# A change to a kernel

A Trainium2 kernel in raw Bass. Each change is traced through the code before it is run; then its result is given, and at the end why.

## The inputs

From the reference program:

~~~python
D_MODEL = 1024
BATCH = 1
SEQ = 512
DEPTH = 1
DEC_BATCH = 1
DEC_SEQ = 64
PAST_LEN = 512
CHUNK = 64
N_META = 16
HEAD_DIM = 64
A_HEADS = 4
B_HEADS = 8
A_WIDTH = A_HEADS * 2 * HEAD_DIM
B_WIDTH = B_HEADS * HEAD_DIM
MIX_WIDTH = A_WIDTH + B_WIDTH
QKV_WIDTH = 3 * MIX_WIDTH
ROT_DIM = HEAD_DIM // 4
ROPE_THETA = 500000.0
Q_BLOCK = 128
N_KEYS = 128
N_EXPERTS = N_KEYS * N_KEYS
PEER_HEADS = 8
PEER_TOPK = 16
D_KEY = 256
TOKEN_BLOCK = 256
EPS = 1e-6
NEG_BIG = -1e30
kernel_name = 'hybrid_diffattn_stickbreak_peer_stream'
_drawn_inputs = setup_inputs
def setup_inputs(seed: int = 0) -> dict:
    key = jax.random.key(seed)
    ks = jax.random.split(key, 19)
    nrm = lambda k, shape, scale=1.0: jax.random.normal(k, shape, jnp.float32) * scale
    t_cache = N_META + PAST_LEN
    return {
        'x_prompt': nrm(ks[0], (BATCH, SEQ, D_MODEL)),
        'x_sample': nrm(ks[1], (DEC_BATCH, DEC_SEQ, D_MODEL)),
        'cache_a_k': nrm(ks[2], (DEPTH, DEC_BATCH, t_cache, A_HEADS, 2 * HEAD_DIM)),
        'cache_a_v': nrm(ks[3], (DEPTH, DEC_BATCH, t_cache, A_HEADS, 2 * HEAD_DIM)),
        'cache_b_k': nrm(ks[4], (DEPTH, DEC_BATCH, t_cache, B_HEADS, HEAD_DIM)),
        'cache_b_v': nrm(ks[5], (DEPTH, DEC_BATCH, t_cache, B_HEADS, HEAD_DIM)),
        'meta_tokens': nrm(ks[6], (N_META, D_MODEL)),
        'g_attn': 1.0 + nrm(ks[7], (DEPTH, D_MODEL), 0.02),
        'w_qkv': nrm(ks[8], (DEPTH, D_MODEL, QKV_WIDTH), D_MODEL ** -0.5),
        'diff_lambda': nrm(ks[9], (DEPTH, 4, HEAD_DIM), 0.1),
        'a_norm_g': 1.0 + nrm(ks[10], (DEPTH, 2 * HEAD_DIM), 0.02),
        'b_norm_g': 1.0 + nrm(ks[11], (DEPTH, HEAD_DIM), 0.02),
        'w_o': nrm(ks[12], (DEPTH, MIX_WIDTH, D_MODEL), MIX_WIDTH ** -0.5),
        'g_ffn': 1.0 + nrm(ks[13], (DEPTH, D_MODEL), 0.02),
        'w_peer_q': nrm(ks[14], (DEPTH, D_MODEL, PEER_HEADS * D_KEY), D_MODEL ** -0.5),
        'peer_sub_keys': nrm(ks[15], (DEPTH, 2, N_KEYS, D_KEY // 2), (D_KEY // 2) ** -0.5),
        'peer_u': nrm(ks[16], (DEPTH, N_EXPERTS, D_MODEL), D_MODEL ** -0.5),
        'peer_v': nrm(ks[17], (DEPTH, N_EXPERTS, D_MODEL), PEER_HEADS ** -0.5),
        'g_final': 1.0 + nrm(ks[18], (D_MODEL,), 0.02),
    }
def setup_inputs(seed=0):
    import zlib
    import numpy as np
    out = dict(_drawn_inputs(seed))
    spreads = {}
    factors = {'diff_lambda': 3.393,
     'a_norm_g': 3.286,
     'b_norm_g': 3.03,
     'g_ffn': 8.462,
     'g_final': 8.307}
    for name, (base, spread) in spreads.items():
        noise = np.random.default_rng([zlib.crc32(name.encode()), seed]).standard_normal(out[name].shape)
        drawn = base * np.exp(spread * noise) if base else spread * noise
        out[name] = __import__('jax').numpy.asarray(drawn.astype(out[name].dtype))
    for name, factor in factors.items():
        out[name] = (out[name] * factor).astype(out[name].dtype)
    return out
~~~

## The kernel

This version passes the check below. Parts that the changes do not touch are left out, as marked.

~~~python
from contextlib import ExitStack
import numpy as np
import concourse.bass as bass
from concourse import mybir
F32 = mybir.dt.float32
F32R = mybir.dt.float32r
U32 = mybir.dt.uint32
ALU = mybir.AluOpType
ACT = mybir.ActivationFunctionType
AX_X = mybir.AxisListType.X
P = 128
D = 1024
KC = D // P
N_META, SEQ, DEC, PAST = 16, 512, 64, 512
HD = 64
AH, BH = 4, 8
KP = N_META + SEQ
T = KP + DEC
TQ = SEQ + DEC
HQ = TQ // 2
HT = T // 2
CHUNK = 64
EPS = 1e-6
LAM_INIT = 0.2
SCALE = HD ** -0.5
NEG = -1e30
LOWEST = -3.0e38
N_QKV, N_WO, N_PQ = 24, 8, 16
B_WO = N_QKV
B_PQ = B_WO + N_WO
# ... lines 31 to 37 stand in the diff
ND = 384
NG_A, NG_B = 128, 64
HEADS, TOPK = 8, 16
PAIRS = HEADS * TOPK
RT_A, RT_B, RT_D0, RT_D1, RT_D2 = 0, 1, 2, 3, 4
RT_TOK = [(ND, NG_A), (ND + NG_A, NG_B), (0, P), (P, P), (2 * P, P)]
RT_HEADS = [HEADS, HEADS // 2, HEADS, HEADS, HEADS]
EARLY = (RT_A, RT_D0, RT_D1)
N_CAND = 112
D2_EARLY = 6
# ... lines 48 to 95 left out
N_HEADS = AH + BH
# ... lines 97 to 99 left out
K_ROWS = [128, 128, 128, 128, 80]
# ... lines 101 to 109 left out
U_COLS = [336, 416, 400, 512]
LOG_BUFS = [2, 1, 1, 1]
# ... lines 112 to 117 left out
A_AT = 5
FIRST_BANK = [0, 2, 4]
NA = 4 * AH
# ... lines 121 to 125 left out
def mean_tile(c):
    return A_AT + 4 * c + 5
# ... lines 128 to 133 left out
def bass_hybrid_step(nc, x_t, consts, tables, gains, lam_p, cache_k, cache_v, cache_vt, w_tiles, sub_keys,
                     u_rows, v_rows, g_rows, y_out, kv_out):
# ... lines 136 to 138 left out
    with ExitStack() as ctx:
        base = [16512]
        def at(name, shape, dt, off):
            return nc.alloc_sbuf_tensor_at(name, shape, dt, offset=off)
# ... lines 143 to 167 left out
        region = base[0]
        assert region <= 229344 - 121472
        off = region
        qkv = at("qkv", [P, 24, T], F32, off)
# ... lines 172 to 180 left out
        k_cache = at("k_cache", [P, 8, T], F32, off)
        wo_hi = at("wo_hi", [P, KC, T], F32R, region)
# ... lines 183 to 189 left out
        ntmp = at("ntmp", [P, 2, T], F32, norm_off + 4 * T * 4)
        sq_sum = at("sq_sum", [P, T], F32, norm_off + 3 * T * 4)
        n1_off = region + 24 * T * 4
        nsq1 = at("nsq1", [P, 2, T], F32, n1_off)
        sq_sum1 = at("sq_sum1", [P, T], F32, n1_off + 2 * T * 4)
        nrs1 = at("nrs1", [P, 8], F32, n1_off + 3 * T * 4)
        off = m0_off
        log_hi, log_lo = [], []
        for u in range(4):
            for part, name in ((log_hi, "log_hi"), (log_lo, "log_lo")):
# ... lines 200 to 205 stand in the diff
        w_two = at("w_two", [P, HD], F32, xh_off + 10752 + 2 * T * 4)
        r_rot = at("r_rot", [HD, T], F32, xh_off + 10752 + 2 * T * 4 + 256)
        t_abs = [at(f"t_abs{k}", [P, 512], F32, xh_off + 2048 * k) for k in range(4)]
        prob = at("prob", [P, PROBS, 512], F32, xh_off + 10752)
        md_hi = at("md_hi", [P, KC, ND], F32R, region)
        md_lo = at("md_lo", [P, KC, ND], F32R, region + KC * ND * 4)
        ring_off = [region + 2 * KC * ND * 4 + 4096 * k for k in range(3)] + [m0_off + 4096 * k for k in range(4)]
        ring = [at(f"ring{k}", [P, D], F32, ring_off[k]) for k in range(RING_V)]
        raw_u = [raw[:, 0], raw[:, 1]] + [at(f"raw{k}", [P, KC, P], F32, m0_off + 8192 + 4096 * (k - 2))[:] for k in (2, 3)]
        mq_hi = at("mq_hi", [P, KC, TQ], F32R, m0_off)
# ... lines 216 to 218 left out
        sc_off = region + 36864
# ... lines 220 to 270 left out
        g_in = [at("g_in0", [P, N_GB, GL_TILES, GB_TOK], F32, sc_off),
                at("g_in1", [P, N_GB, GL_TILES, GB_TOK], F32, region)]
# ... lines 273 to 280 left out
        ps = ctx.enter_context(nc.psum_tensor("ps", [P, 8, 512], F32))
# ... lines 282 to 290 left out
        tables_in, caches_in, va_cache_in = sem("tables_in"), sem("caches_in"), sem("va_cache_in")
        rot_in, rot_back = sem("rot_in"), sem("rot_back")
# ... lines 293 to 299 left out
        nm_sq, nm_sum, nm_ln, nm_fac = sem("nm_sq"), sem("nm_sum"), sem("nm_ln"), sem("nm_fac")
        nm_x, nm_hi, nm_lo = sem("nm_x"), sem("nm_hi"), sem("nm_lo")
        factor1_ready = sem("factor1_ready")
        vt_done, vt_taken = sem("vt_done"), sem("vt_taken")
        rope_step, rope_done = sem("rope_step"), sem("rope_done")
        lam_in_s = sem("lam_in_s")
        samples_copied = sem("samples_copied")
# ... lines 307 to 311 left out
        a_step, a_w, a_t, a_wt, a_o, a_out = (sem("a_step"), sem("a_w"), sem("a_t"), sem("a_wt"), sem("a_o"),
                                              sem("a_out"))
        ak_stored, bkv_stored = sem("ak_stored"), sem("bkv_stored")
        av_stored = [sem(f"av_stored{h}") for h in range(AH)]
# ... lines 316 to 332 left out
        v_hi_ready, v_ready = sem("v_hi_ready"), sem("v_ready")
        act_in_s = [sem(f"act_in{k}") for k in range(3)]
        g_in_s = [sem("g_in0"), sem("g_in1")]
        b_sum, b_folded = sem("b_sum"), sem("b_folded")
        h_in, fin_step = sem("h_in"), sem("fin_step")
        y_sum, y_sq, y_std, y_rs, y_ready = sem("y_sum"), sem("y_sq"), sem("y_std"), sem("y_rs"), sem("y_ready")
        y_stored = sem("y_stored")
        block = ctx.enter_context(nc.Block())
        MULT, ADD, SUB = ALU.mult, ALU.add, ALU.subtract
        def merged(c):
# ... lines 343 to 348 stand in the diff
            return SAMPLED.index(w) + 1
        def a_rows(s):
            return [N_META, N_META + 2 * P, N_META + 3 * P, KP][s % 4], [2 * P, P, P, HD][s % 4]
        def groups_of(i, lag):
            g0 = G_PER * (i - G_AT - lag)
            return [g for g in range(g0, g0 + G_PER) if 0 <= g < N_GRP]
        ring_slots, last_use, landings = [], [None] * RING_V, [0] * RING_V
        for op in range(N_OPS):
            k = op % RING_U if op < RING_AT else (op - RING_AT) % RING_V
            landings[k] += 1
# ... lines 359 to 373 left out
        def _(sp):
# ... lines 375 to 379 left out
            def load_tile(n):
                sp.wait_ge(w_split, n + 1)
                w = QKV_TILES[n] if n < N_QKV else n
# ... lines 383 to 387 left out
            def move_out(p):
                w = QKV_TILES[p]
# ... lines 390 to 394 left out
                if w < 8:
                    h = w - 4
                    if h:
                        sp.wait_ge(rot_back, 64 * h)
                    for t, c in enumerate((h, 4 + h)):
                        for m in range(2):
                            o, r = 32 * t + 16 * m, HD * m
                            sp.dma_start(r_own[o:o + 16, :], qkv[r:r + 16, c, :]).then_inc(rot_in, 16)
                            sp.dma_start(r_rot[o:o + 8, :], qkv[r + 8:r + 16, c, :]).then_inc(rot_in, 16)
                            sp.dma_start(r_rot[o + 8:o + 16, :], qkv[r:r + 8, c, :]).then_inc(rot_in, 16)
                    sp.wait_ge(rope_done, h + 1)
                    for t, c in enumerate((h, 4 + h)):
                        for m in range(2):
                            o, r = 32 * t + 16 * m, HD * m
                            sp.dma_start(qkv[r:r + 16, c, :], r_own[o:o + 16, :]).then_inc(rot_back, 16)
                elif w < 12:
                    sp.dma_start(kv_out[1][:, w - 8, :], qkv[:, w, :]).then_inc(av_stored[w - 8], 16)
                else:
                    sp.dma_start(kv_out[w // 4 - 2][:, w % 4, :], qkv[:, w, :]).then_inc(bkv_stored, 16)
            for n in range(1, N_QKV + 2):
# ... lines 415 to 417 left out
            move_out(N_QKV - 2)
            move_out(N_QKV - 1)
            load_tile(N_QKV + 2)
# ... lines 421 to 426 left out
            for n in range(N_QKV + 3, B_U + 2):
# ... lines 428 to 438 left out
            def load_v(i):
                if i < 4:
                    sp.wait_ge(hot_used, N_GRP)
                elif i < V_SLOTS:
# ... lines 443 to 518 left out
        def _(pool):
            pool.wait_ge(x_in[KC - 1], 16)
            pool.dma_start(lam_in[:], lam_p.partition_broadcast(P)).then_inc(lam_in_s, 16)
            pool.dma_start(tab[:], tables).then_inc(tables_in, 16)
            pool.dma_start(k_cache[:, :, 0:KP], cache_k).then_inc(caches_in, 16)
            pool.dma_start(vs_t[:, :, 0:N_META], cache_vt).then_inc(caches_in, 16)
            pool.dma_start(vb_cache[:], cache_v[:, :, 512:1024]).then_inc(caches_in, 16)
            pool.wait_ge(norm_sems["n1"]["sq"], KC)
            pool.wait_ge(norm_sems["n1"]["lo"], KC)
            pool.dma_start(va_cache[:], cache_v[:, :, 0:512]).then_inc(va_cache_in, 16)
# ... lines 529 to 542 stand in the diff
            pool.dma_start(subk[:], sub_keys).then_inc(subk_in, 16)
            pool.wait_ge(norm_sems["n2"]["lo"], KC)
            pool.dma_start(g_bc[:], g_rows[0, :].partition_broadcast(P)).then_inc(bc_in, 16)
            for s, (table, blk, k) in enumerate(OPS):
                if s == 0:
                    pool.wait_ge(idx_ready, 1)
                if s == N_UA:
                    pool.wait_ge(idx_ready, 2)
                slot, _, before = ring_slots[s]
                if before is not None:
# ... lines 553 to 559 left out
        def _(pe):
# ... lines 561 to 593 left out
            def turn_values(n, c, tail):
                w = (8 if c < 4 else 16) + c
                pe.wait_ge(free_qkv, evicted(w))
                if c or tail:
                    pe.wait_ge(vt_taken, 2 * c + tail)
                if n > A_AT:
                    pe.wait_ge(nm_ln, 2 * len([j for j in range(AH) if mean_tile(j) < n + tail]))
                    pe.wait_ge(a_prob, a_maps(min(NA, n - A_AT)))
                if not tail:
                    for kt in range(4):
                        mm = nc.tensor.transpose(ps[:, 5, kt * P:(kt + 1) * P], qkv[:, w, kt * P:(kt + 1) * P], ident)
                else:
                    pe.wait_ge(caches_in, 48)
                    pe.wait_ge(samples_copied, samples_upto(w))
                    nc.tensor.transpose(ps[0:80, 5, 0:P], qkv[:, w, 512:T], ident)
                    mm = nc.tensor.transpose(ps[0:80, 5, P:2 * P], vs_t[:, c, :], ident)
                mm.then_inc(vt_done, 1)
            def a_scores(s):
# ... lines 612 to 616 left out
                pe.wait_ge(rot_back, 64 * h + 64)
                if kind == 2:
                    pe.wait_ge(vt_taken, 2 * len([n for n in V_COLS if n < A_AT + s]))
                if kind == 2 and h >= 1:
                    pe.wait_ge(nm_ln, 2 * h)
                if kind == 3:
                    pe.wait_ge(caches_in, 48)
                    pe.wait_ge(samples_copied, samples_upto(4 + h))
                for i, o, w in A_SUB[kind]:
                    for b0 in range(0, w, 512):
                        n = min(512, w - b0)
                        for m in range(2):
                            r = slice(HD * m, HD * m + HD)
                            if kind < 3:
                                dst = ps[:, 2 + 2 * m + b0 // 512, o:o + n]
                                q, k = qkv[r, h, N_META + P * i:N_META + P * (i + 1)], qkv[r, 4 + h, b0:b0 + n]
                            else:
                                dst = ps[r, 2 + b0 // 512, 0:n]
                                q, k = qkv[r, h, KP:T], k_cache[r, h, b0:b0 + n]
# ... lines 636 to 638 left out
            def a_turn(s):
                kind, main = s % 4, A_MAIN[s % 4]
                pe.wait_ge(a_w, s + 1)
                if s:
                    pe.wait_ge(a_wt, s)
                    pe.wait_ge(a_out, s)
                    pe.wait_ge(nm_ln, 2 * len([c for c in range(AH) if mean_tile(c) <= A_AT + s]))
# ... lines 646 to 661 left out
            def a_values(s):
# ... lines 663 to 665 left out
                pe.wait_ge(vt_taken, 2 * h + 2)
# ... lines 667 to 682 left out
            def means(c, bank, tail):
                pe.wait_ge(nm_sq, c + 1)
                for b, o, n in ((bank, 0, 512), (tail, 512, TQ - 512)):
                    if c < AH:
                        mm = nc.tensor.matmul(ps[:, b, 0:n], ones, qkv[:, c, o:o + n], start=True, stop=True)
                    else:
                        for r in (0, HD):
                            mm = nc.tensor.matmul(ps[r:r + HD, b, 0:n], ones[r:r + HD, 0:HD], qkv[r:r + HD, c, o:o + n],
                                                  start=True, stop=True)
                mm.then_inc(nm_sum, 1)
            def b_means(c, half):
                if half == 0:
                    pe.wait_ge(nm_sq, c + 1)
                else:
                    pe.wait_ge(nm_ln, 2 * c + 1)
                o = HQ * half
                for r in (0, HD):
                    mm = nc.tensor.matmul(ps[r:r + HD, 7, HD:HD + HQ], ones[r:r + HD, 0:HD], qkv[r:r + HD, c, o:o + HQ],
                                          start=True, stop=True)
                mm.then_inc(nm_sum, 1)
            def qk(h, kind, kt, dst, start):
                r, c = 64 * (h % 2), h // 2
                rows = K_ROWS[kt]
                if kind == "p":
                    k = qkv[r:r + 64, 16 + c, kt * P:kt * P + rows]
                    q = qkv[r:r + 64, 12 + c, N_META + Q_FROM[kt]:KP]
                else:
                    k = k_cache[r:r + 64, 4 + c, kt * P:kt * P + rows]
                    q = qkv[r:r + 64, 12 + c, KP:T]
                return nc.tensor.matmul(dst, k, q, start=start, stop=True, skip_group_check=True)
            def b_add(idx, lhs, rhs, rows, o, n):
                return nc.tensor.matmul(ps[0:rows, bank_of(idx), o:o + n], lhs, rhs, start=False, stop=True,
                                        skip_group_check=True)
            def b_logits(first):
                pair = (first, first + 1)
                for g, (kind, kt, o, n) in enumerate(GROUPS[b_at(first)[1]]):
                    for idx in pair:
                        qk(b_at(idx)[0], kind, kt, ps[0:K_ROWS[kt], bank_of(idx), o:o + n], g == 0)
                for idx in pair:
                    u = b_at(idx)[1]
                    if u == 0:
                        mm = b_add(idx, ident_r[0:80, 0:80], negm_r[0:80, 0:80], 80, 256, 80)
                    else:
                        for _, kt, o, n in GROUPS[u]:
                            nm, m0 = (P - 16, 16) if kt == 0 else (P, 0)
                            mm = b_add(idx, ident_r[:], negm_r[:, m0:m0 + nm], P, o, nm)
                    mm.then_inc(b_z, 1)
            def b_sums(idx):
# ... lines 731 to 739 stand in the diff
                            b_add(idx, ones_r[0:r2, :], rhs, P, 0, 64 * k2)
                        b_add(idx, tri_r[:], logs(lg, 0, P, 0, 256), P, 0, 256)
# ... lines 742 to 748 stand in the diff
                                b_add(idx, ones_r[0:r2, :], logs(lg, v, r2, at_k, n - c), P, o + c, n - c)
                            v, at_k = P_AT[kt]
                            mm = b_add(idx, tri_r[:], logs(lg, v, P, at_k, n), P, o, n)
                mm.then_inc(b_cum, 1)
            def b_values(first):
                pair = (first, first + 1)
                u = b_at(first)[1]
                pe.wait_ge(b_prob, first + 2)
                if first == 0:
                    pe.wait_ge(vt_taken, 16)
                    pe.wait_ge(a_out, NA)
                if u == 0 and first >= 8:
                    pe.wait_ge(b_out, first // 8)
                for g, (kind, kt, o, n) in enumerate(GROUPS[u]):
                    rows = K_ROWS[kt]
                    for idx in pair:
# ... lines 765 to 769 left out
                        else:
                            v = v_nat[0:rows, kt, vc:vc + 64]
                            dst, start = ps[r:r + 64, 6, Q_FROM[kt]:512], kt == 4
                        mm = nc.tensor.matmul(dst, v, prob[0:rows, idx % PROBS, o:o + n], start=start, stop=True,
                                              skip_group_check=True)
                        if g == len(GROUPS[u]) - 1:
                            mm.then_inc(b_av, 1)
            def projection(n):
                def ready(h):
                    if n >= 3:
# ... lines 780 to 785 stand in the diff
                    if n == 2 and i == 23:
                        pe.wait_ge(norm_sems["n1"]["rs"], 2)
                        spread("n1", 6, T, 1, lambda b, m: nrs1[0:m, b:b + 1].broadcast_to((m, P)))
                    if i == 3 and 0 <= n - A_AT - 1 < NA:
                        a_turn(n - A_AT - 1)
                    if i == 10 and 0 <= n - A_AT < NA:
                        a_scores(n - A_AT)
                    if i in (16, 42) and n in V_COLS:
                        turn_values(n, V_COLS[n], i // 42)
                    if i == 28 and 0 <= n - A_AT - 1 < NA:
                        a_values(n - A_AT - 1)
                    for c in range(AH):
                        if i == 22 and n == mean_tile(c):
# ... lines 799 to 816 stand in the diff
                     chunk=split_of("n1") if n == 0 else None, beside=beside)
            pe.wait_ge(consts_in, 32)
            for n in range(N_QKV):
                projection(n)
            for j in range(2, N_BP + B_LAG + 1):
                for c in range(AH, KC - 2):
                    if j == 4 * (c - AH) + 9:
                        b_means(c, 0)
                if j < N_BP:
                    if j == 3:
                        pe.wait_ge(free_qkv, 2 * N_QKV)
                        pe.wait_ge(samples_copied, len(SAMPLED))
                    if j >= 3:
                        pe.wait_ge(b_prob, 2 * j - 4)
                        b_logits(2 * j)
                for c in range(AH, KC - 2):
                    if j == 4 * (c - AH) + 10:
# ... lines 834 to 853 left out
            pe.wait_ge(nm_ln, 2 * KC - 2)
# ... lines 855 to 976 left out
        def _(act):
            def hi_part(n, slot, k):
                act.wait_ge(raw_in[slot], k * 16)
                act.wait_ge(half_done, n * 2 + 2)
                nc.scalar.copy(w_hi[:, slot], raw[:, slot]).then_inc(hi_ready, 1)
            nc.scalar.preload_act_table_set("sqrt_and_others")
            act.wait_ge(consts_in, 32)
            n1 = norm_sems["n1"]
            for c in range(KC):
                act.wait_ge(x_in[c], 16)
                nc.scalar.mul(m0_hi[:, c, :], xh[:, c, :], gn[:, G_ATTN + c:G_ATTN + c + 1]).then_inc(n1["hi"], 1)
                if c == 1:
                    hi_part(0, 0, 1)
            for c in range(KC):
                if c >= 2:
                    act.wait_ge(n1["added"], c - 1)
# ... lines 993 to 998 stand in the diff
                                     scale=1.0 / D).then_inc(n1["std"], 1)
            nc.scalar.preload_act_table_set("natural_log_exp_and_others")
            def take_values(c, tail):
                act.wait_ge(vt_done, 2 * c + tail + 1)
                if not tail:
                    dst, src = v_nat[:, 0:4, P * c:P * c + P], ps[:, 5, 0:512]
                else:
                    dst, src = v_nat[0:80, 4:6, P * c:P * c + P], ps[0:80, 5, 0:2 * P]
                nc.scalar.copy(dst, src.rearrange("p (k c) -> p k c", c=P)).then_inc(vt_taken, 1)
# ... lines 1008 to 1033 left out
            def a_given(s):
# ... lines 1035 to 1037 left out
                nc.scalar.copy(qkv[:, 8 + s // 4, q0:q0 + n], ps[:, 7, 256:256 + n]).then_inc(a_out, 1)
            def nm_square(c):
                if c < AH:
                    act.wait_ge(a_out, 4 * c + 4)
                else:
                    act.wait_ge(b_out, c - AH + 1)
                    act.wait_ge(ak_stored, 16 * AH)
                nc.scalar.square(qkv[:, c, 0:TQ], merged(c)).then_inc(nm_sq, 1)
            def nm_log(c, src, o, n):
                nc.scalar.activation(qkv[:, c, o:o + n], src, ACT.Ln, bias=eps,
                                     scale=1.0 / (P if c < AH else HD)).then_inc(nm_ln, 1)
            def nm_logs(c, bank, tail):
                act.wait_ge(nm_sum, c + 1 if c < AH else c + 3)
# ... lines 1051 to 1055 left out
            def nm_factor(c):
                act.wait_ge(nm_ln, 2 * c + 2)
                nc.scalar.activation(qkv[:, c, 0:TQ], qkv[:, c, 0:TQ], ACT.Exp, scale=-0.5).then_inc(nm_fac, 1)
# ... lines 1059 to 1061 left out
            def b_units(j):
                pair = (2 * j, 2 * j + 1)
                units = UNITS[j % 4]
                for idx in pair:
                    act.wait_ge(b_z, idx + 1)
                    if idx >= 4:
                        act.wait_ge(b_lo, idx - 3)
                    for rows, o, n in units:
                        e = nc.scalar.activation(t_abs[idx % 4][0:rows, o:o + n], ps[0:rows, bank_of(idx), o:o + n], ACT.Abs)
                    e.then_inc(b_abs, 1)
                for idx in pair:
                    act.wait_ge(b_abs, idx + 1)
                    for rows, o, n in units:
                        t = t_abs[idx % 4][0:rows, o:o + n]
                        e = nc.scalar.activation(t, t, ACT.Exp, scale=-1.0)
                    e.then_inc(b_exp, 1)
                for idx in pair:
                    act.wait_ge(b_exp, idx + 1)
                    for rows, o, n in units:
                        t = t_abs[idx % 4][0:rows, o:o + n]
# ... lines 1082 to 1088 stand in the diff
                    nc.scalar.copy(ident_r[:], ident)
                    nc.scalar.copy(negm_r[:], negm).then_inc(b_consts, 1)
                if n == 3:
                    act.wait_ge(lam_step, 2)
                    nc.scalar.activation(lam[:, 2:4], lam[:, 0:2], ACT.Exp).then_inc(lam_exp, 1)
                s = n - A_AT
                if 0 <= s - 1 < NA:
                    a_turned(s - 1)
                if n in V_COLS:
# ... lines 1098 to 1103 stand in the diff
                        nm_factor(c)
                    if n == mean_tile(c) + 1:
                        nm_high(c)
                if 0 <= s - 1 < NA:
                    a_given(s - 1)
                for c in range(AH):
                    if n == mean_tile(c) - 1:
# ... lines 1111 to 1118 stand in the diff
                        act.wait_ge(b_cum, idx + 1)
                        if idx >= PROBS:
                            act.wait_ge(b_av, idx - PROBS + 1)
                        for rows, o, n in UNITS[b_at(idx)[1]]:
                            e = nc.scalar.activation(prob[0:rows, idx % PROBS, o:o + n], ps[0:rows, bank_of(idx), o:o + n],
                                                     ACT.Exp)
                        e.then_inc(b_prob, 1)
                if j == N_BP + 1:
                    nm_logs(KC - 2, 4, 5)
                for c in range(AH, KC - 2):
# ... lines 1129 to 1136 stand in the diff
                    b_units(j)
# ... lines 1138 to 1143 stand in the diff
            nm_square(KC - 1)
            nm_high(KC - 2)
            nm_logs(KC - 1, 4, 5)
            nm_factor(KC - 1)
            nm_high(KC - 1)
            def residual_highs(c):
                x = xh[:, c, N_META:T]
                nc.scalar.mul(mq_hi[:, c], x, gn[:, G_FFN + c:G_FFN + c + 1]).then_inc(mq_hi_done, 1)
                if c >= 2:
                    act.wait_ge(norm_sems["n2"]["added"], c - 1)
                nc.scalar.square(nsq[:, c % 2, 0:TQ], x).then_inc(norm_sems["n2"]["sq"], 1)
            for u in range(N_WO):
                if u >= 1:
                    hi_part(B_WO + u + 1, (u + 1) % 2, (B_WO + u + 1) // 2 + 1)
# ... lines 1158 to 1169 left out
            for u in range(N_PQ):
                n = B_PQ + u
                hi_part(n + 1, (u + 1) % 2, (n + 1) // 2 + 1)
# ... lines 1173 to 1287 left out
        def _(dve):
            TT, TS = nc.vector.tensor_tensor, nc.vector.tensor_scalar
            def lo_part(n, slot, src=None):
                dve.wait_ge(hi_ready, n + 1)
                TT(w_lo[:, slot], raw[:, slot] if src is None else src, w_hi[:, slot].bitcast(F32), SUB).then_inc(w_split, 1)
# ... lines 1293 to 1299 left out
            def lambdas():
                dve.wait_ge(lam_in_s, 16)
                lp = lam_in[:].rearrange("p (a b d) -> p a b d", a=2, b=2)
                TT(lp[:, :, 0, :], lp[:, :, 0, :], lp[:, :, 1, :], MULT).then_inc(lam_step, 1)
                dve.wait_ge(lam_step, 1)
                nc.vector.tensor_reduce(lam[:, 0:2], lp[:, :, 0, :], AX_X, ADD).then_inc(lam_step, 1)
                dve.wait_ge(lam_exp, 1)
                TT(lam[:, 4:5], lam[:, 3:4], lam[:, 2:3], SUB).then_inc(lam_step, 1)
                dve.wait_ge(lam_step, 3)
                TS(lam[:, 5:6], lam[:, 4:5], -LAM_INIT, None, ADD).then_inc(lam_step, 1)
                TS(gn[:, G_A:G_A + 1], gn[:, G_A:G_A + 1], 1.0 - LAM_INIT, None, MULT).then_inc(lam_step, 1)
                dve.wait_ge(lam_step, 5)
                nc.vector.memset(lam[0:HD, 6:7], 1.0)
                nc.vector.tensor_copy(lam[HD:P, 6:7], lam[HD:P, 5:6]).then_inc(lam_step, 1)
                dve.wait_ge(lam_step, 6)
            dve.wait_ge(consts_in, 32)
            n1 = norm_sems["n1"]
            for c in range(KC):
                dve.wait_ge(n1["hi"], c + 1)
                nc.vector.scalar_tensor_tensor(m0_lo[:, c, :], xh[:, c, :], gn[:, G_ATTN + c:G_ATTN + c + 1],
                                               m0_hi[:, c, :].bitcast(F32), MULT, SUB).then_inc(n1["lo"], 1)
                if c == 1:
                    lo_part(0, 0)
            for c in range(1, KC):
# ... lines 1324 to 1333 stand in the diff
            k_step = 0
            def a_step_done(ins):
                nonlocal k_step
                ins.then_inc(a_step, 1)
                k_step += 1
                dve.wait_ge(a_step, k_step)
            def a_greatest(s):
                dve.wait_ge(a_s, 2 * s + 2)
                if s % 4 == 3:
                    nc.vector.tensor_reduce(stat[:, 0:1], psf[:, 1024:1024 + T], AX_X, ALU.max, negate=True).then_inc(a_neg, 1)
                    return
                for _, o, w in A_SUB[s % 4]:
                    e0 = o + w
                    if w > 512:
                        nc.vector.memset(ps_maps[0:CHUNK, :, e0 - CHUNK:512], NEG)
                        last = nc.vector.memset(ps_maps[0:CHUNK, :, 512:e0], NEG)
                    else:
                        last = nc.vector.memset(ps_maps[0:CHUNK, :, e0 - CHUNK:e0], NEG)
                a_step_done(last)
                for t, (_, o, w) in enumerate(A_SUB[s % 4]):
                    last = nc.vector.tensor_reduce(stat[:, 2 * t:2 * t + 2], ps_maps[:, :, o:o + w], AX_X, ALU.max, negate=True)
                last.then_inc(a_neg, 1)
            def a_combine(s):
                kind = s % 4
                n, subs = A_MAPS[kind], A_SUB[kind]
                dve.wait_ge(a_prob, a_maps(s + 1))
                a_step_done(nc.vector.reciprocal(stat[:, 8:8 + n], stat[:, 4:4 + n]))
                if kind == 3:
                    TS(w_two[:], two, stat[:, 8:9], lam[:, 6:7], MULT, MULT).then_inc(a_w, 1)
                    return
                for t, (_, o, w) in enumerate(subs):
                    TS(stat[:, 12 + t:13 + t], stat[:, 9 + 2 * t:10 + 2 * t], lam[:, 5:6], None, MULT)
                    last = TS(p_a[:, 0, o:o + w], p_a[:, 0, o:o + w], stat[:, 8 + 2 * t:9 + 2 * t], None, MULT)
                a_step_done(last)
                for t, (_, o, w) in enumerate(subs):
                    last = nc.vector.scalar_tensor_tensor(p_a[:, 0, o:o + w], p_a[:, 1, o:o + w], stat[:, 12 + t:13 + t],
                                                          p_a[:, 0, o:o + w], MULT, ADD)
                last.then_inc(a_w, 1)
            def nm_scaled(c):
                dve.wait_ge(nm_fac, c + 1)
                nc.vector.scalar_tensor_tensor(merged(c), merged(c), gn[:, G_A:G_A + 1] if c < AH else gn[:, G_B:G_B + 1],
                                               qkv[:, c, 0:TQ], MULT, MULT).then_inc(nm_x, 1)
            def nm_low(c):
                dve.wait_ge(nm_hi, c + 1)
                TT(wo_lo[:, c, 0:TQ], merged(c), wo_hi[:, c, 0:TQ].bitcast(F32), SUB).then_inc(nm_lo, 1)
            def take_half(u, h):
                dve.wait_ge(half_done, 2 * u + h + 5)
                dst, src = qkv[:, QKV_TILES[u], h * HT:(h + 1) * HT], ps[:, proj_bank(u) + h, 0:HT]
                f = factor1[:, h * HT:(h + 1) * HT]
                if QKV_TILES[u] // 4 in (0, 3):
                    nc.vector.scalar_tensor_tensor(dst, src, SCALE, f, MULT, MULT).then_inc(free_qkv, 1)
                else:
                    TT(dst, src, f, MULT).then_inc(free_qkv, 1)
            def rope(h):
                dve.wait_ge(rot_in, 192 * h + 192)
                TT(r_own[:], r_own[:], tab[:, 0, :], MULT).then_inc(rope_step, 1)
# ... lines 1390 to 1419 stand in the diff
                    t = t_abs[idx % 4][0:rows, o:o + n]
                    last = nc.vector.scalar_tensor_tensor(t, ps[0:rows, bank_of(idx), o:o + n], 0.0, t, ALU.max, ADD)
                last.then_inc(b_soft, 1)
# ... lines 1423 to 1429 stand in the diff
                if c >= LOG_BUFS[u]:
                    dve.wait_ge(b_cum, 8 * (c + 1 - LOG_BUFS[u]))
                for rows, o, n in UNITS[u]:
                    t, hi, _ = log_parts(idx, rows, o, n)
                    last = nc.vector.tensor_copy(hi, t)
                last.then_inc(b_hi, 1)
            def log_low(idx):
                dve.wait_ge(b_hi, idx + 1)
                for rows, o, n in UNITS[b_at(idx)[1]]:
                    t, hi, lo = log_parts(idx, rows, o, n)
                    last = TT(lo, t, hi.bitcast(F32), SUB)
                last.then_inc(b_lo, 1)
            def b_taken(c):
                dve.wait_ge(b_av, 8 * c + 8)
                if c >= 1:
                    dve.wait_ge(nm_ln, 2 * min(AH + c, KC - 2))
                else:
# ... lines 1447 to 1452 stand in the diff
                if j == 3:
                    lo_part(B_WO + 1, 1)
                if j == 12:
                    nm_scaled(AH)
                if j == 14:
# ... lines 1458 to 1464 stand in the diff
            for c in (KC - 2, KC - 1):
                nm_scaled(c)
                nm_low(c)
            def route_low(c):
                dve.wait_ge(mq_hi_done, c + 1)
                nc.vector.scalar_tensor_tensor(mq_lo[:, c], xh[:, c, N_META:T], gn[:, G_FFN + c:G_FFN + c + 1],
                                               mq_hi[:, c].bitcast(F32), MULT, SUB).then_inc(mq_lo_done, 1)
            for u in range(N_WO):
                if u >= 1:
                    lo_part(B_WO + u + 1, (u + 1) % 2)
# ... lines 1475 to 1511 left out
            for u in range(N_PQ):
                lo_part(B_PQ + u + 1, (u + 1) % 2)
# ... lines 1514 to 1637 left out
            def gathered(s):
                table, blk, k = OPS[s]
                slot, n, _ = ring_slots[s]
                rows = ring[slot][:]
# ... lines 1642 to 1650 left out
                if table == "u":
                    nc.vector.tensor_tensor_reduce(rows, rows, x_n[:, blk], 1.0, 0.0, MULT, ADD,
# ... lines 1653 to 1657 left out
                if k < 2:
                    TS(dst, rows, by, None, MULT).then_inc(gath_used, 1)
                else:
                    dve.wait_ge(gath_used, s - 1)
                    nc.vector.scalar_tensor_tensor(dst, rows, by, dst, MULT, ADD).then_inc(gath_used, 1)
# ... lines 1663 to 1669 left out
            def product(i):
# ... lines 1671 to 1675 left out
                elif i % 4 == 0:
# ... lines 1677 to 1694 left out
            for i in range(N_EXP):
                for g in groups_of(i, 0):
                    one_hot(g)
                if i + 1 < N_EXP:
                    lo_part(B_U + i + 1, (i + 1) % 2, raw_u[(i + 1) % RAW_SLOTS])
# ... lines 1700 to 1786 left out
def kernel(x_prompt, x_sample, cache_a_k, cache_a_v, cache_b_k, cache_b_v, meta_tokens, g_attn, w_qkv,
# ... lines 1788 to 1796 left out
    def k_t(c):
        return np.asarray(c).reshape(KP, 4, P).transpose(2, 1, 0)
    cache_k = np.concatenate([k_t(cache_a_k[0, 0]), k_t(cache_b_k[0, 0])], axis=1)
    va, vb = np.asarray(cache_a_v)[0, 0].reshape(KP, 512), np.asarray(cache_b_v)[0, 0].reshape(KP, 512)
# ... lines 1801 to 1824 left out
    a_shape, b_shape = (1, 1, -1, AH, 2 * HD), (1, 1, -1, BH, HD)
    parts = [(a_k, a_shape), (a_v, a_shape), (b_k, b_shape), (b_v, b_shape)]
    return ((np.ascontiguousarray(y[None, :SEQ]), np.ascontiguousarray(y[None, SEQ:]))
            + tuple(np.ascontiguousarray(a[:KP].reshape(s)) for a, s in parts)
            + tuple(np.ascontiguousarray(a[KP:].reshape(s)) for a, s in parts))
~~~

## The check

Each version is built for the chip and then run in the instruction-level simulator with its race detector on. The run must end, and the outputs must be finite and agree with the reference within bounds. A version can fail by a data race, a semaphore race, a deadlock, NaN or inf, wrong values, a read of memory that it has not written, or a refusal by the build. The simulator fills memory that was never written with NaN and refuses most reads of bytes that still belong to an earlier tile.

## Change 1, to the kernel above

~~~diff
--- before.py
+++ after.py
@@ -31,7 +31,7 @@
 B_U = B_PQ + N_PQ
 N_EXP = 128
 QKV_TILES = [0, 4, 8, 1, 5, 9, 2, 6, 10, 3, 7, 11, 20, 21, 22, 23, 16, 12, 17, 13, 18, 14, 19, 15]
-SAMPLED = [w for w in QKV_TILES if w // 4 in (1, 2, 4, 5)]
+SAMPLED = [8, 4, 9, 5, 10, 6, 11, 7] + [w for w in QKV_TILES if w // 4 in (4, 5)]
 V_COLS = {4: 0, 8: 1, 12: 2, 16: 3, 17: 4, 18: 5, 20: 6, 21: 7}
 def evicted(w):
     return 2 * QKV_TILES.index(w) + 2
@@ -200,6 +200,7 @@
                 part.append(at(f"{name}{u}", [P, LOG_BUFS[u], 2, U_COLS[u]], F32R, off))
                 off += LOG_BUFS[u] * 2 * U_COLS[u] * 4
         assert off <= region
+        log_first = [at(f"log_first{k}", [P, 2, U_COLS[0]], F32R, region + 5 * T * 4 + 8 * U_COLS[0] * k) for k in range(2)]
         wt_a = at("wt_a", [P, 5, P], F32, xh_off)
         va_cache = at("va_cache", [P, 4, 512], F32, xh_off + 2560)
         p_a = at("p_a", [P, 2, T], F32, xh_off + 10752)
@@ -343,6 +344,10 @@
             return qkv[:, 8 + c if c < 4 else 16 + c, N_META:T]
         def proj_bank(n):
             return FIRST_BANK[n] if n < 3 else 6 if n == N_QKV - 1 else 0
+        def logs_of(part, u, h):
+            if u == 0 and h < 2:
+                return log_first[part]
+            return (log_hi, log_lo)[part][u][:, (h // 2) % LOG_BUFS[u]]
         def bank_of(idx):
             return (idx + 2) % 6
         def samples_upto(w):
@@ -529,14 +534,14 @@
             for w in QKV_TILES:
                 c = w % 4
                 pool.wait_ge(free_qkv, evicted(w))
-                if w // 4 == 1:
-                    pool.wait_ge(rot_back, 64 * c + 64)
-                    nc.gpsimd.tensor_copy(k_cache[:, c, KP:T], qkv[:, w, KP:T]).then_inc(samples_copied, 1)
-                    pool.dma_start(kv_out[0][:, c, :], qkv[:, w, :]).then_inc(ak_stored, 16)
-                elif w // 4 in (2, 5):
+                if w // 4 in (2, 5):
                     nc.gpsimd.tensor_copy(vs_t[:, c + w // 20 * 4, N_META:80], qkv[:, w, KP:T]).then_inc(samples_copied, 1)
                 elif w // 4 == 4:
                     nc.gpsimd.tensor_copy(k_cache[:, 4 + c, KP:T], qkv[:, w, KP:T]).then_inc(samples_copied, 1)
+                if w // 4 == 2:
+                    pool.wait_ge(rot_back, 64 * c + 64)
+                    nc.gpsimd.tensor_copy(k_cache[:, c, KP:T], qkv[:, 4 + c, KP:T]).then_inc(samples_copied, 1)
+                    pool.dma_start(kv_out[0][:, c, :], qkv[:, 4 + c, :]).then_inc(ak_stored, 16)
             pool.wait_ge(bkv_stored, 16 * 8)
             pool.wait_ge(ak_stored, 16 * 4)
             pool.wait_ge(half_done, 4 + 2 * B_PQ)
@@ -731,9 +736,9 @@
                 h, u = b_at(idx)
                 pe.wait_ge(b_lo, idx + 1)
                 def logs(lg, v, rows, o, n):
-                    return lg[v][0:rows, (h // 2) % LOG_BUFS[v], h % 2, o:o + n]
+                    return logs_of(lg, v, h)[0:rows, h % 2, o:o + n]
                 if u == 0:
-                    for lg in (log_hi, log_lo):
+                    for lg in range(2):
                         for k2 in range(4, 0, -1):
                             r2 = K_ROWS[k2]
                             rhs = logs(lg, 0, r2, S_AT[k2], 64).unsqueeze(1).broadcast_to((r2, k2, 64))
@@ -742,7 +747,7 @@
                         mm = b_add(idx, tri_r[0:80, 0:80], logs(lg, 0, 80, 256, 80), 80, 256, 80)
                 else:
                     for _, kt, o, n in GROUPS[u]:
-                        for lg in (log_hi, log_lo):
+                        for lg in range(2):
                             for k2 in range(4, kt, -1):
                                 c, r2 = Q_FROM[k2] - Q_FROM[kt], K_ROWS[k2]
                                 v, at_k = P_AT[k2]
@@ -780,6 +785,7 @@
                         pe.wait_ge(free_qkv, h + 1 if n == 3 else 2 * n + h - 1)
                     if n == N_QKV - 1:
                         pe.wait_ge(a_out, NA)
+                        pe.wait_ge(nm_ln, 2 * AH)
                 def beside(i):
                     if n == 1 and i == 36:
                         stat("n1", sq_sum1, T, 7).then_inc(norm_sems["n1"]["sum"], 1)
@@ -799,18 +805,17 @@
                             pe.wait_ge(vt_taken, 2 * len([m for m in V_COLS if m <= n]) - (n in V_COLS))
                             pe.wait_ge(a_wt, min(NA, 4 * c + 5))
                             means(c, 5, 6)
-                    if i == 42 and n == N_QKV - 2:
+                    if i == 4 and n == N_QKV - 2:
                         pe.wait_ge(b_consts, 1)
                         pe.wait_ge(caches_in, 48)
                         pe.wait_ge(samples_copied, samples_upto(16))
                         pe.wait_ge(free_qkv, evicted(12))
                         pe.wait_ge(a_prob, a_maps(NA))
-                        pe.wait_ge(nm_ln, 2 * AH)
+                        b_logits(0)
+                    if i == 4 and n == N_QKV - 1:
                         pe.wait_ge(vt_taken, 16)
-                        b_logits(0)
-                    if i == 14 and n == N_QKV - 1:
                         b_logits(2)
-                    if i == 40 and n == N_QKV - 1:
+                    if i == 34 and n == N_QKV - 1:
                         pe.wait_ge(free_qkv, 2 * N_QKV - 2)
                         b_logits(4)
                 tile(n, n % 2, proj_bank(n), m0_hi, m0_lo, 0, HT, ready,
@@ -993,6 +998,7 @@
                 nc.scalar.square(nsq1[:, c % 2, :], xh[:, c, :]).then_inc(n1["sq"], 1)
                 if c == 3:
                     hi_part(1, 1, 1)
+            hi_part(2, 0, 2)
             act.wait_ge(n1["sum"], 1)
             for m, o, n in ((P, 0, 4), (T - 4 * P, 4, 1)):
                 nc.scalar.activation(nrs1[0:m, o:o + n], ps[0:m, 7, o:o + n], ACT.Sqrt, bias=eps[0:m],
@@ -1082,7 +1088,8 @@
                         e = nc.scalar.activation(t, t, ACT.Ln, bias=1.0)
                     e.then_inc(b_ln, 1)
             for n in range(1, N_QKV):
-                hi_part(n + 1, (n + 1) % 2, (n + 1) // 2 + 1)
+                if n >= 2:
+                    hi_part(n + 1, (n + 1) % 2, (n + 1) // 2 + 1)
                 if n == 2:
                     nc.scalar.mul(ones_r[:], ones, -1.0)
                     nc.scalar.mul(tri_r[:], tri, -1.0)
@@ -1098,6 +1105,8 @@
                     take_values(V_COLS[n], 0)
                 if 0 <= s < NA:
                     a_exps(s)
+                if n == N_QKV - 2:
+                    b_units(0)
                 for c in range(AH):
                     if n == mean_tile(c):
                         nm_logs(c, 5, 6)
@@ -1111,8 +1120,6 @@
                         nm_square(c)
                 if n in V_COLS:
                     take_values(V_COLS[n], 1)
-                if n == N_QKV - 2:
-                    b_units(0)
             for j in range(1, N_BP + B_LAG):
                 if j >= B_LAG:
                     for idx in (2 * (j - B_LAG), 2 * (j - B_LAG) + 1):
@@ -1129,8 +1136,6 @@
                     k = j - 4 * (c - AH)
                     if k in (9, 10):
                         nm_half(c, k - 9)
-                    if k == 11:
-                        nm_factor(c)
                     if k == 13:
                         nm_high(c)
                 if j < N_BP:
@@ -1138,6 +1143,8 @@
                 if j == 2:
                     hi_part(B_WO + 1, 1, (B_WO + 1) // 2 + 1)
                 for c in range(AH, KC - 1):
+                    if c < KC - 2 and j == 4 * (c - AH) + 11:
+                        nm_factor(c)
                     if j == 4 * (c - AH) + 7:
                         nm_square(c)
             nm_factor(KC - 2)
@@ -1324,10 +1331,10 @@
                 add_squares("n1", c, nsq1, sq_sum1, T)
                 if c == 3:
                     lo_part(1, 1)
+            lo_part(2, 0)
             dve.wait_ge(n1["std"], 2)
             for m, o, n in ((P, 0, 4), (T - 4 * P, 4, 1)):
                 nc.vector.reciprocal(nrs1[0:m, o:o + n], nrs1[0:m, o:o + n]).then_inc(n1["rs"], 1)
-            lo_part(2, 0)
             dve.wait_ge(factored["n1"], 1)
             nc.vector.tensor_copy(factor1[:], psf[:, 512 * 6:512 * 6 + T]).then_inc(factor1_ready, 1)
             dve.wait_ge(factor1_ready, 1)
@@ -1390,30 +1397,6 @@
                 TT(r_rot[:], r_rot[:], tab[:, 1, :], MULT).then_inc(rope_step, 1)
                 dve.wait_ge(rope_step, 2 * h + 2)
                 TT(r_own[:], r_own[:], r_rot[:], ADD).then_inc(rope_done, 1)
-            for u in range(N_QKV):
-                s = u - A_AT
-                if u == 1:
-                    lo_part(3, 1)
-                elif u >= 3:
-                    lo_part(u + 1, (u + 1) % 2)
-                if 0 <= s < NA:
-                    a_greatest(s)
-                take_half(u, 0)
-                if 0 <= s < NA:
-                    a_combine(s)
-                for c in range(AH):
-                    if u == mean_tile(c) + 1:
-                        nm_scaled(c)
-                    if u == mean_tile(c) + 2:
-                        nm_low(c)
-                if u % 3 == 0 and 0 < u <= 3 * AH:
-                    if u == 3:
-                        dve.wait_ge(tables_in, 16)
-                    rope(u // 3 - 1)
-                take_half(u, 1)
-                if u == 2:
-                    lambdas()
-            nm_low(AH - 1)
             def softplus(idx):
                 dve.wait_ge(b_ln, idx + 1)
                 for rows, o, n in UNITS[b_at(idx)[1]]:
@@ -1423,7 +1406,7 @@
             def log_parts(idx, rows, o, n):
                 h, u = b_at(idx)
                 return (t_abs[idx % 4][0:rows, o:o + n],
-                        *(lg[u][0:rows, (h // 2) % LOG_BUFS[u], h % 2, o:o + n] for lg in (log_hi, log_lo)))
+                        *(logs_of(lg, u, h)[0:rows, h % 2, o:o + n] for lg in range(2)))
             def log_high(idx):
                 u, c = b_at(idx)[1], idx // 8
                 dve.wait_ge(b_soft, idx + 1)
@@ -1447,6 +1430,37 @@
                     dve.wait_ge(bkv_stored, 16 * 8)
                 nc.vector.tensor_copy(qkv[:, 20 + c, N_META:KP], ps[:, 6, :])
                 nc.vector.tensor_copy(qkv[:, 20 + c, KP:T], ps[:, 7, 0:64]).then_inc(b_out, 1)
+            def first_units():
+                dve.wait_ge(ak_stored, 16 * AH)
+                for part in (softplus, log_high, log_low):
+                    for idx in range(2):
+                        part(idx)
+            for u in range(N_QKV):
+                s = u - A_AT
+                if u == 1:
+                    lo_part(3, 1)
+                elif u >= 3:
+                    lo_part(u + 1, (u + 1) % 2)
+                if 0 <= s < NA:
+                    a_greatest(s)
+                if u == N_QKV - 1:
+                    first_units()
+                take_half(u, 0)
+                if 0 <= s < NA:
+                    a_combine(s)
+                for c in range(AH):
+                    if u == mean_tile(c) + 1:
+                        nm_scaled(c)
+                    if u == mean_tile(c) + 2:
+                        nm_low(c)
+                take_half(u, 1)
+                if u % 3 == 0 and 0 < u <= 3 * AH:
+                    if u == 3:
+                        dve.wait_ge(tables_in, 16)
+                    rope(u // 3 - 1)
+                if u == 2:
+                    lambdas()
+            nm_low(AH - 1)
             for j in range(N_BP):
                 if j >= 6 and j % 4 == 2:
                     b_taken(j // 4 - 1)
@@ -1458,7 +1472,8 @@
                     nm_low(AH)
                 for part in (softplus, log_high, log_low):
                     for idx in (2 * j, 2 * j + 1):
-                        part(idx)
+                        if j >= 1:
+                            part(idx)
             nm_scaled(AH + 1)
             nm_low(AH + 1)
             b_taken(BH // 2 - 1)
~~~

### Trace

1. Hunks in order.
 - `SAMPLED` order; semaphore `samples_copied`.
 - `log_first`: two F32R [P,2,336] buffers at `region + 5*T*4`, over `qkv` tiles.
 - `logs_of`, picking `log_first` for u=0, h<2.
 - Pool copies the A keys' samples and stores the keys after the value tile (`k_cache`, `ak_stored`).
 - `b_sums` indexes through `logs_of`.
 - `ready` for n=23 gains `nm_ln >= 8`.
 - `b_logits(0)`, `(2)`, `(4)` move to n=22 i=4, n=23 i=4, n=23 i=34 (banks 2,3; 4,5; 0,1).
 - `hi_part(2)` and `lo_part(2)` move earlier.
 - `b_units(0)` goes before `nm_logs(3)`.
 - `nm_factor(4)` and `(5)` go after `b_units(j)`.
 - The DVE projection loop moves below the helpers, with `first_units` at u=23, `rope` after `take_half(u, 1)`, and j=0 parts skipped.

2. Sample counts. The new list is 8,4,9,5,10,6,11,7,20,21,22,23,16,17,18,19. Pool meets 0, 4, 8: nothing at 0 and 4, then at 8 the value copy (count 1) and the key copy (count 2). At 9: 3, 4. At 11: 7, 8. Then 20 gives 9 and 16 gives 13; the total is 16. So `samples_upto(8)`=1, `samples_upto(4)`=2, `samples_upto(16)`=13, each matching its copy. The key copy reads `qkv[:, 4 + c, KP:T]` after `rot_back, 64 * c + 64`, and `free_qkv` for tile 8+c exceeds that of 4+c. Every count agrees with its producer.

3. Can Pool now block a reader? Tail `turn_values` at n=4, 8, 12, 16 need counts 1, 3, 5, 7, hence rotations through none, h=0, 1, 2. `rope(0..2)` run at u=3, 6, 9. `a_scores` kind 3 runs at n=8+4h and needs `rope(h)` at u=3h+3. At n=17 the tail needs count 9, so `rope(3)` at u=12. All are earlier tiles.

4. Does `rope` after `take_half(u, 1)` make a cycle? SP sits on `rope_done` in `move_out`, so later loads wait. `rope(0)` at u=3 now needs tile 3's second half. The lines placing `move_out` beside `load_tile` are left out. The old order already did `lo_part(4)` before `rope(0)` at u=3, so tile 4 is loaded without that rope; tile 3 needs less. At u=12, `lo_part(13)` likewise precedes `rope(3)`. PE at n=12 needs scores s=7, which is h=1, rotated at u=6. No cycle.

5. Early `hi_part(2, 0, 2)`. It waits `half_done` 6, while `take_half(0, 1)` waits the same 2·0+1+5=6, so it means tile 0 done. Tile 0 needs `lo_part(0)` and the split input, all earlier on ACT and DVE. ACT has issued all eight squares first, and DVE all adds before `lo_part(2, 0)`; `n1["sum"]` from PE n=1 i=36 needs neither moved line. `w_lo` slot 0 is overwritten only after `hi_ready` 3, so after tile 0. The loop skips n=1 and resumes with `hi_part(3)` at n=2: no duplicate or gap.

6. `log_first` bytes. T=592, so a tile is 2368 B. The start is 11840; each buffer is 2·336·4=2688 B, the step 8·336=2688, the end 17216. That is tiles 5 and 6 and the first 640 B of tile 7. Who still reads those keys at u=23? PE scores to s=14: DVE passed `a_s, 2 * s + 2` in `a_greatest`. Key stores: `dve.wait_ge(ak_stored, 16 * AH)` takes the full 64, which the Trainium skill's DMA page requires for all data landed. The rotation DMAs precede those stores through `rot_back`.

7. Is Pool's own `tensor_copy` of `qkv[:, 5, KP:T]` ordered with DVE? `ak_stored` follows a DMA that need not wait for the copy. But `softplus(0)` waits `b_ln`, from ACT after `b_z`, from PE after `samples_copied` 13, which covers counts 4 and 6. `log_high` follows on DVE. Ordered.

8. How long must `log_first` survive? The pair 0,1 is u=0, h=0,1. Later `b_sums` of idx 2 to 7 may read it through `P_AT` with v=0, again by `logs_of` with h<2, so writer and readers agree. The next writer of tile 5 is `nm_square(5)` at j=11, waiting `b_out` 2, hence `b_taken(1)` after `b_av` 16; PE is in program order, so those reads are done. `nm_square(4)` at j=7 touches tile 4 only, ending at 11840 at most. `wo_hi` tiles 5 to 7 come later still, and `nm_high(0..3)` use tiles 0 to 3. The offset of `wo_lo` is in left-out lines.

9. Why not the old log buffers: they lie from `m0_off`, where `m0_hi` feeds projection 23. Index 0,1 now avoid them; j=1 writes them after `take_half(23, 1)`. `logs_of` yields [P,2,cols] on both branches, so `[0:rows, h % 2, o:o + n]` has the same rank as before.

10. Banks. `bank_of` gives 2,3 for idx 0,1. Their last use is `a_scores(15)`, read by DVE then ACT, closed by `a_prob, a_maps(NA)`. `means(3, 5, 6)` is in 5 and 6, so dropping `nm_ln` before `b_logits(0)` loses nothing there. `b_logits(2)` in 4,5 at n=23 follows `ready`'s new `nm_ln` 8 and `vt_taken` 16. Projection 23 in 6,7 gets `nm_ln` 8 and `a_out` 16 in `ready`. `b_logits(4)` in 0,1 waits `free_qkv` 46, tile 22 taken. The PSUM page's bank-and-quadrant collision rule is met by these waits.

11. `t_abs` 0 and 1 cover `wt_a` and part of `va_cache`. `b_units(0)` follows `b_z`, issued after `a_values(15)` at n=21; the TensorE page says matmuls complete in program order. Closed.

12. Deadlock at the tail? ACT n=22: `hi_part(23)` needs tile 21; `b_units(0)` needs PE n=22 i=4, whose waits are tile 17's eviction, count 13 and `a_prob`; `nm_logs(3)` then needs i=22. PE n=23 needs `nm_ln` 8. DVE u=23: `lo_part(24)` needs tile 22, `first_units` needs `b_ln` 2 from ACT n=22, then `take_half(23, 0)`. ACT's `nm_high(3)` waits `nm_scaled(3)`, later on DVE but not needed by projection 23. Acyclic.

13. `nm_factor(4)` at j=11 after `b_units(11)`, which needs `b_lo` 20 from DVE j=9. DVE `nm_scaled(4)` is at j=12. For c=5, j=15, and `nm_scaled(5)` follows the DVE loop. No loop arises.

14. Skipping j=0 parts leaves `b_soft`, `b_hi` and `b_lo` counted 1, 2 by `first_units`, then 3 onward. The riskiest access is `log_first` over live key tiles, closed by `ak_stored` 64, `a_s`, and `samples_copied` through `b_ln`. The forecast is a pass, with residue only in left-out allocation and SP lines.

Verdict before the run: it passes the check (chance of passing: 88 in 100).

### Result

The version passed the check. It also gave the right result on a Trainium2 chip.

## Why change 1 passed

A near version failed with a data race:

~~~text
PsumBankConflict: PSUM bank conflict (core 0): PE WRITE(ps) and the earlier Activation READ(ps) both use PSUM bank 6, partitions 0-31, and nothing orders them: the earlier instruction is Activation instruction #177 and engine PE is only synchronized with Activation instructions through #163.
Prior Instruction I-13231 : ACT Activation out=[dt.float32@qkv_66_set+2288:[[14208, 128], [1, 64]]] in=[dt.float32@ps_set+3072:[[4096, 128], [1, 64]], dt.float32@cst_51_set+1040:[[1041, 128], [1, 1]], 0.0078125, 0] func=ActivationFunctionType.Ln  update:S[nm_ln]++1
[cut]
~~~

From that version to this one:

~~~diff
--- before.py
+++ after.py
@@ -786,4 +786,5 @@
                     if n == N_QKV - 1:
                         pe.wait_ge(a_out, NA)
+                        pe.wait_ge(nm_ln, 2 * AH)
                 def beside(i):
                     if n == 1 and i == 36:
@@ -814,5 +815,4 @@
                     if i == 4 and n == N_QKV - 1:
                         pe.wait_ge(vt_taken, 16)
-                        pe.wait_ge(nm_ln, 2 * AH)
                         b_logits(2)
                     if i == 34 and n == N_QKV - 1:
~~~

The easiest place to break is PSUM bank 6. `proj_bank` returns 6 for projection 23, and `means(3, 5, 6)`, issued in projection 22 at i=22, puts its tail sums in the same bank. ACT takes that tail with a `Ln`.

The old kernel waited `nm_ln, 2 * AH` before `b_logits(0)` in projection 22. The change drops that wait and puts it in `ready` for n=23, beside `a_out, NA`, so projection 23 is held before it writes.

The near version waited only at i == 4 of projection 23, with `b_logits(2)`; matmuls into bank 6 could already have gone out. Its message names an ACT `Ln` read at `ps_set+3072`, which is 6·512, width 64, scale 1/128, written to `qkv` at 2288 = 3·592 + 512: the tail of mean 3, one of the eight `nm_ln` increments that the wait counts. The PE write is likely projection 23's first; its instruction is not printed. The deciding rule, that two engines may not use one bank and quadrant unordered, comes from the message and the PSUM skill page.

The new `log_first` buffers over key tiles 5 to 7 hold through `ak_stored` 64, the `a_s` wait, and `samples_copied` 13 carried by `b_z` and `b_ln`.

The trace in hindsight. Step 10 decided it: it put `means(3, 5, 6)` in banks 5 and 6 and gave projection 23 "`nm_ln` 8 and `a_out` 16 in `ready`", the very wait the near version placed too late. Steps 6 to 8 closed the larger new overlap, and their bytes recount: 11840, 2688, 17216, 640.



Step 4 rested on left-out `move_out` placement, and step 8 left the `wo_lo` offset open. Steps 5 and 9 lean on the unprinted tile body and `m0_hi` offset. The simulator pass settles these for the simulator; the right result on the chip is a separate run.

To carry over. When a wait is moved later so that some matmuls can start earlier, list every PSUM bank it guarded, and check that it still stands before the first write into each, including the projection's own banks.
